# A change to a kernel

A Trainium2 kernel in raw Bass. Each change is traced through the code before it is run; then its result is given, and at the end why.

## The inputs

From the reference program:

~~~python
D_MODEL = 1024
BATCH = 1
SEQ = 256
DEPTH = 2
N_MEM = 256
POOL_WINDOWS = (2, 4, 8, 16)
N_POOL_GROUPS = 4
POOL_WIDTH = D_MODEL // 2
POOL_GROUP = POOL_WIDTH // N_POOL_GROUPS
CONV_WIDTH = D_MODEL // 2
CONV_K = 3
N_XHEADS = 4
XHEAD_DIM = D_MODEL // N_XHEADS
D_FF = 2816
N_EXPERTS = 8
TOP_K = 2
D_FF_EXPERT = 3584
EPS = 1e-6
N_DENSE = (DEPTH + 1) // 2
N_MOE = DEPTH // 2
IN_WIDTH = POOL_WIDTH + 3 * CONV_WIDTH + 2 * D_MODEL
kernel_name = "hybrid_pool_shortconv_xattn_moe"
_drawn_inputs = setup_inputs
def setup_inputs(seed: int = 0) -> dict:
    key = jax.random.key(seed)
    ks = jax.random.split(key, 32)
    f32 = jnp.float32
    def nrm(k, shape, fan_in):
        return jax.random.normal(k, shape, f32) * (fan_in ** -0.5)
    def gain(k, shape):
        return 1.0 + 0.05 * jax.random.normal(k, shape, f32)
    return {
        "x": jax.random.normal(ks[0], (BATCH, SEQ, D_MODEL), f32),
        "mem": jax.random.normal(ks[1], (BATCH, N_MEM, D_MODEL), f32),
        "g_mix": gain(ks[2], (DEPTH, D_MODEL)),
        "w_in": nrm(ks[3], (DEPTH, D_MODEL, IN_WIDTH), D_MODEL),
        "w_pool_group": nrm(ks[4], (DEPTH, N_POOL_GROUPS, POOL_GROUP, POOL_GROUP), POOL_GROUP),
        "pool_scale": gain(ks[5], (DEPTH, POOL_WIDTH)),
        "w_pool_out": nrm(ks[6], (DEPTH, POOL_WIDTH, D_MODEL), POOL_WIDTH),
        "conv_w": nrm(ks[7], (DEPTH, CONV_K, CONV_WIDTH), CONV_K),
        "w_conv_out": nrm(ks[8], (DEPTH, CONV_WIDTH, D_MODEL), CONV_WIDTH),
        "w_mix_out": nrm(ks[9], (DEPTH, D_MODEL, D_MODEL), D_MODEL),
        "g_xattn": gain(ks[10], (DEPTH, D_MODEL)),
        "g_mem": gain(ks[11], (DEPTH, D_MODEL)),
        "w_xq": nrm(ks[12], (DEPTH, D_MODEL, D_MODEL), D_MODEL),
        "w_xk": nrm(ks[13], (DEPTH, D_MODEL, D_MODEL), D_MODEL),
        "w_xv": nrm(ks[14], (DEPTH, D_MODEL, D_MODEL), D_MODEL),
        "w_xo": nrm(ks[15], (DEPTH, D_MODEL, D_MODEL), D_MODEL),
        "g_ffn": gain(ks[16], (DEPTH, D_MODEL)),
        "w_ff_gate": nrm(ks[17], (N_DENSE, D_MODEL, D_FF), D_MODEL),
        "w_ff_up": nrm(ks[18], (N_DENSE, D_MODEL, D_FF), D_MODEL),
        "w_ff_down": nrm(ks[19], (N_DENSE, D_FF, D_MODEL), D_FF),
        "w_router": nrm(ks[20], (N_MOE, D_MODEL, N_EXPERTS), D_MODEL),
        "w_e_gate": nrm(ks[21], (N_MOE, N_EXPERTS, D_MODEL, D_FF_EXPERT), D_MODEL),
        "w_e_up": nrm(ks[22], (N_MOE, N_EXPERTS, D_MODEL, D_FF_EXPERT), D_MODEL),
        "w_e_down": nrm(ks[23], (N_MOE, N_EXPERTS, D_FF_EXPERT, D_MODEL), D_FF_EXPERT),
        "g_final": gain(ks[24], (D_MODEL,)),
    }
def setup_inputs(seed=0):
    import zlib
    import numpy as np
    out = dict(_drawn_inputs(seed))
    spreads = {}
    factors = {'g_xattn': 3.273, 'g_mem': 2.887}
    for name, (base, spread) in spreads.items():
        noise = np.random.default_rng([zlib.crc32(name.encode()), seed]).standard_normal(out[name].shape)
        drawn = base * np.exp(spread * noise) if base else spread * noise
        out[name] = __import__('jax').numpy.asarray(drawn.astype(out[name].dtype))
    for name, factor in factors.items():
        out[name] = (out[name] * factor).astype(out[name].dtype)
    return out
~~~

## The kernel

This version passes the check below. Parts that the changes do not touch are left out, as marked.

~~~python
import concourse.bass as bass
from concourse import mybir
F32 = mybir.dt.float32
F32R = mybir.dt.float32r
I32 = mybir.dt.int32
ALU = mybir.AluOpType
ACT = mybir.ActivationFunctionType
AX_X = mybir.AxisListType.X
P = 128
EPS = 1e-6
UNIT = 2048
RAW = 6
SPL = 3
BIG = 3.0e38
def trunk(nc, a, out):
    SEQ, D = a["x"].shape[1:]
    DEPTH = a["w_in"].shape[0]
    NT, KD = SEQ // P, D // P
# ... lines 19 to 21 left out
    NE, DFE = a["w_e_gate"].shape[1], a["w_e_gate"].shape[3]
    NH = 4
    HD = D // NH
    C = 512
    NJ = DFE // C
    BODY = 6 * NJ
    WINDOWS = (2, 4, 8, 16)
    PAD = max(WINDOWS)
# ... lines 30 to 66 left out
    U0 = len(units)
    G_MIX, G_XATTN, G_MEM, G_FFN = (i * DEPTH * KD for i in range(4))
# ... lines 69 to 71 left out
    base = (nc.sbuf_base + 63) // 64 * 64
    at = {"top": base}
    def place(name, shape, dt, where=None):
        size = 4
        for s in shape[1:]:
            size *= s
        if where is None:
            where = at["top"]
            at["top"] += (size + 63) // 64 * 64
        return nc.alloc_sbuf_tensor_at(name, shape, dt, offset=where)
# ... lines 82 to 85 left out
    Ah = place("a_hi", [P, KD, SEQ], F32R)
    Al = place("a_lo", [P, KD, SEQ], F32R)
    Bh = place("b_hi", [P, KD, SEQ], F32R)
    Bl = place("b_lo", [P, KD, SEQ], F32R)
# ... lines 90 to 95 left out
    sc = at["top"]
    at["top"] += 32768
    ident = place("ident", [P, P], F32)
# ... lines 99 to 101 left out
    wrt = place("w_rout", [P, KD, NE], F32)
# ... lines 103 to 113 left out
    xn = place("x_norm", [P, NT, D], F32, sc)
    xm = place("mem_norm", [P, NT, D], F32, sc + 24576)
    rows = place("const_rows", [P, P], F32, sc + 8192)
    cg = place("c_gateT", [P, NG, SEQ], F32, sc)
    bg = place("b_gateT", [P, NG, SEQ], F32, sc + 4096)
    up = place("u_pool_pad", [P, NG, PAD + SEQ], F32, sc + 8192)
    s1 = place("win_sum1", [P, NG, PAD + SEQ], F32, sc + 12544)
    s2 = place("win_sum2", [P, NG, PAD + SEQ], F32, sc + 16896)
    pp = place("pooledT", [P, NG, SEQ], F32, sc + 21248)
    zc = place("conv_in_pad", [P, NG, CK - 1 + SEQ], F32, sc + 25344)
    qT = place("qT", [P, KD, SEQ], F32, sc)
    pr = place("probs", [P, NH, NT, SEQ], F32, sc + 8192)
    pT = place("probsT", [P, NH, NT, SEQ], F32, sc + 16384)
    Fh = place("ff_hi", [P, FT, SEQ], F32R, sc)
# ... lines 128 to 134 stand in the diff
        t = place(name, shape, dt, m0 + moe.off)
        n = 4
        for s in shape[1:]:
            n *= s
        moe.off += (n + 63) // 64 * 64
# ... lines 140 to 146 stand in the diff
    tri = moe("strict_upper", [P, P], F32)
    ones = moe("ones", [P, P], F32)
# ... lines 149 to 157 stand in the diff
    nvis = moe("n_visits", [P, 2], I32)
    aTh = [Mh[:, 2 * i:2 * i + 2, :].rearrange("p a b -> p (a b)").rearrange("p (f c) -> p f c", c=P) for i in range(2)]
# ... lines 160 to 167 stand in the diff
        hi_ready lo_ready unit_used sumsq_ready rstd_ready xn_ready tp_done hi_evac h_ready pads_ready u_ready b_ready
# ... lines 169 to 175 stand in the diff
    with contextlib.ExitStack() as ctx:
        ctx.enter_context(nc.sbuf_tensor("arena", [P, arena_size // 4], F32))
        ps = ctx.enter_context(nc.psum_tensor("ps", [P, 8, 512], F32))
        s = {n: ctx.enter_context(nc.semaphore(n)) for n in names}
        raw_loaded = [ctx.enter_context(nc.semaphore(f"raw_loaded{i}")) for i in range(RAW)]
        pair_free = [ctx.enter_context(nc.semaphore(f"pair_free{i}")) for i in range(3)]
        tp_free = [ctx.enter_context(nc.semaphore(f"tp_free{i}")) for i in range(2)]
        def pair(c):
            b = 2 * (c % 3)
            return ps[:, b:b + 2, :].rearrange("p a b -> p (a b)")
        def tiles_of(c, n=4):
            return pair(c)[:, 0:n * SEQ].rearrange("p (d t) -> p d t", t=SEQ)
        def bank(b):
            return ps[:, b, :]
# ... lines 190 to 209 left out
        def u_free(c):
            return c // 3 + 1
        with nc.Block() as block:
            @block.sync
            def _(sp):
# ... lines 215 to 227 left out
                sp.dma_start(wrt[:], a["w_router"][0].rearrange("(k p) e -> p k e", p=P)).then_inc(s["wrt_loaded"], 16)
                for u in range(4, U0):
                    if u == q_start[0] + 4:
                        sp.wait_ge(s["merged_ready"], 2)
# ... lines 232 to 235 left out
                sp.wait_ge(s["merged_ready"], 2 * DEPTH)
                sp.dma_start(gbc[:], a["g_ffn"][1:2, :].broadcast_to([P, D])).then_inc(s["gbc_loaded"], 16)
                def load_expert_unit(i, e, v):
# ... lines 239 to 241 left out
                    if w == "down":
                        src = a["w_e_down"][0][bass.ds(e, 1), (j * 4 + part * 2) * P:(j * 4 + part * 2 + 2) * P, :]
                        dst = t[:, :].rearrange("p (k n) -> p k n", k=2)
                    else:
                        src = a["w_e_" + w][0][bass.ds(e, 1), part * C:(part + 1) * C, j * C:(j + 1) * C]
                        dst = t[:, :].rearrange("p (k n) -> p k n", k=4)
                    sp.wait_ge(s["lo_ready"], v * BODY + (u - RAW + 1))
                    sp.dma_start(dst, src.rearrange("e (k p) n -> p (e k) n", p=P)).then_inc(raw_loaded[u % RAW], 16)
# ... lines 250 to 252 left out
                sp.wait_ge(s["visits_ready"], 1)
                visits = sp.value_load(nvis[0:1, 0:1], min_val=NE, max_val=2 * NE)
# ... lines 255 to 261 left out
            def _(pool):
                chain = [0]
                def link(ins):
                    chain[0] += 1
                    ins.then_inc(s["pool_chain"], 1)
                    pool.wait_ge(s["pool_chain"], chain[0])
                link(pool.memset(ident[:], 0.0))
                link(pool.affine_select(out=ident[:], in_=ident[:], compare_op=ALU.not_equal, fill=1.0, base=0,
                                        pattern=[[-1, P]], channel_multiplier=1))
# ... lines 271 to 275 left out
                pool.memset(rows[ROWS // 32 * 32:, :], 0.0).then_inc(s["setup_done"], 1)
                def root(n, parts):
                    pool.wait_ge(s["sumsq_ready"], parts)
                    link(pool.tensor_tensor(sst[:, n, 0, :], ss[:, n, 0, :], ss[:, n, 1, :], ALU.add))
                    link(pool.tensor_scalar(sst[:, n, 1, :], sst[:, n, 0, :], 1.0 / D, EPS, ALU.mult, ALU.add))
                    pool.tensor_tensor(rstd[:, n, :], sst[:, n, 1, :], mhalf[:], ALU.pow).then_inc(s["rstd_ready"], 1)
                def pads(u_first):
                    pool.wait_ge(s["unit_used"], u_first + 1)
# ... lines 284 to 287 left out
                pads(z_start[0])
                for n in range(2, 6):
                    root(n, 4 * n + 4)
# ... lines 291 to 304 stand in the diff
                p = At()
                def copy(dst, src, scale=1.0):
                    return act.activation(dst, src, ACT.Copy, scale=scale)
                def split_to(u):
                    while p.u <= min(u, U0 - 1):
                        n = p.u
                        act.wait_ge(raw_loaded[n % RAW], 16 * (n // RAW + 1))
                        if n >= SPL:
                            act.wait_ge(s["unit_used"], n - SPL + 1)
                        size = units[n][2] * units[n][4]
                        copy(whi[n % SPL][:, 0:size], raw[n % RAW][:, 0:size]).then_inc(s["hi_ready"], 1)
                        p.u += 1
                def sumsq(src, junk, c):
                    for t in range(NT):
                        act.activation(junk[:, t, c * C:(c + 1) * C], src[:, t, c * C:(c + 1) * C], ACT.Square,
                                       accum_out=ss[:, p.n, c, t:t + 1]).then_inc(s["sumsq_ready"], 1)
                def x_sumsq():
                    for c in range(2):
                        n = p.c - 2 + c
# ... lines 324 to 339 stand in the diff
                    act.wait_ge(s["unit_used"], ue + 1)
                mem_junk = Bl[:, :, :].rearrange("p a b -> p (a b)").rearrange("p (t d) -> p t d", t=NT)
                rows_src = [("g_mix", G_MIX), ("g_xattn", G_XATTN), ("g_mem", G_MEM), ("g_ffn", G_FFN)]
                for n, r in rows_src:
                    act.dma_start(rows[r:r + DEPTH * KD, :], a[n].rearrange("l (k p) -> (l k) p", p=P)
                                  ).then_inc(s["const_loaded"], 16)
                act.wait_ge(s["setup_done"], 1)
# ... lines 347 to 360 left out
                copy(cT[:], bank(7)[:, 0:ROWS]).then_inc(s["consts_used"], 1)
# ... lines 362 to 364 left out
                for c in range(2):
                    chunk_in(ue)
                    copy(kT[:, 4 * c:4 * c + 4, :], tiles_of(p.c)).then_inc(pair_free[p.c % 3], 1)
# ... lines 368 to 371 left out
                copy(cols(vv, 0), pair(p.c).rearrange("p (t n) -> p t n", t=NT)).then_inc(pair_free[p.c % 3], 1)
                p.c += 1
                for l in range(DEPTH):
                    ue += 2
                    chunk_in(ue)
                    copy(up[:, :, PAD:], tiles_of(p.c)).then_inc(pair_free[p.c % 3], 1)
# ... lines 378 to 380 left out
                    copy(cg[:, :, :], tiles_of(p.c)).then_inc(pair_free[p.c % 3], 1)
# ... lines 382 to 384 left out
                    copy(bg[:, :, :], tiles_of(p.c)).then_inc(pair_free[p.c % 3], 1)
                    p.c += 2
                    ue += 2
                    for i in range(4):
# ... lines 389 to 393 left out
                        if i == 1:
                            act.wait_ge(s["conv_ready"], l + 1)
                            copy(Bh[:, 4:8, :], cg[:, :, :]).then_inc(s["hi_evac"], 1)
# ... lines 397 to 428 left out
                    for h in range(NH):
                        act.wait_ge(s["max_ready"], NH * l + h + 1)
                        src = bank(2 * ((p.c + h // 2) % 3) + h % 2).rearrange("p (t m) -> p t m", t=NT)
# ... lines 432 to 436 left out
                    def probs_t(h):
                        act.wait_ge(s["tp_done"], p.q + 1)
                        copy(pT[:, h, :, :], bank(6 + p.q % 2).rearrange("p (m t) -> p m t", m=NT)
                             ).then_inc(tp_free[p.q % 2], 1)
                        p.q += 1
                    def o_hi(h):
                        act.wait_ge(s["o_done"], NH * l + h + 1)
                        src = bank(2 * ((p.c + h // 2) % 3) + h % 2).rearrange("p (d t) -> p d t", d=2)
                        copy(Ah[:, 2 * h:2 * h + 2, :], src).then_inc(s["hi_evac"], 1)
# ... lines 446 to 463 left out
                    if l == 0:
                        for c in range(2):
                            ue += 2
                            chunk_in(ue)
                            copy(kT[:, 4 * c:4 * c + 4, :], tiles_of(p.c)).then_inc(pair_free[p.c % 3], 1)
                            p.c += 1
                        evac_norm(Ah, G_FFN)
                        for f in range(2):
                            for i, (c0, n) in enumerate(FCH):
# ... lines 473 to 480 left out
                                act.wait_ge(pair_free[(p.c - 1) % 3], u_free(p.c - 1))
                                copy(Fh[:, 4 * i:4 * i + nf, :], st2[i % 2][:, 0:nf, :]).then_inc(s["hi_evac"], 1)
# ... lines 483 to 487 left out
                        ue += 2
                        chunk_in(ue)
                        copy(cols(vv, 0), pair(p.c).rearrange("p (t n) -> p t n", t=NT)).then_inc(pair_free[p.c % 3], 1)
# ... lines 491 to 502 stand in the diff
                    act.wait_ge(s["unit_used"], v * BODY + (u - SPL + 1))
                    copy(whi[u % SPL][:], raw[u % RAW][:]).then_inc(s["hi_ready"], 1)
                def gathered_hi(n):
                    act.wait_ge(s["g_done"], n)
                    copy(heh, ps[:, 2:4, :].rearrange("p a (k c) -> p (a k) c", c=P)).then_inc(s["hehi_ready"], 1)
# ... lines 508 to 523 stand in the diff
                                if j:
                                    act.wait_ge(s["act_ready"], v * NJ + j)
                                act.activation(silu_t[:], bank(2 * (j % 2)), ACT.Silu).then_inc(s["silu_ready"], 1)
# ... lines 527 to 533 stand in the diff
                chain = [0]
                def link(ins):
                    chain[0] += 1
                    ins.then_inc(s["dve_chain"], 1)
                    dve.wait_ge(s["dve_chain"], chain[0])
                def split_to(u):
                    while p.u <= min(u, U0 - 1):
# ... lines 541 to 543 left out
                        dve.tensor_tensor(wlo[n % SPL][:, 0:size], raw[n % RAW][:, 0:size],
                                          whi[n % SPL][:, 0:size].bitcast(F32), ALU.subtract).then_inc(s["lo_ready"], 1)
                        p.u += 1
                def minus(dst, src, hi):
                    return dve.tensor_tensor(dst, src, hi.bitcast(F32), ALU.subtract)
                def hi_wait():
                    p.h += 1
                    dve.wait_ge(s["hi_evac"], p.h)
                def normalize(src, dst):
                    dve.wait_ge(s["rstd_ready"], p.n + 1)
                    for t in range(NT):
                        dve.tensor_scalar(dst[:, t, :], src[:, t, :], rstd[:, p.n, t:t + 1], None, ALU.mult
                                          ).then_inc(s["xn_ready"], 1)
                    p.n += 1
                def evac_norm(dst, hi, row):
                    for kk in range(KD // 2):
                        hi_wait()
                        src = bank(6 + p.q % 2).rearrange("p (k t) -> p k t", k=2)
                        for k in range(2):
                            n = 2 * kk + k
                            ins = dve.scalar_tensor_tensor(out=dst[:, n, :], in0=src[:, k, :],
                                                           scalar=cT[:, row + n:row + n + 1],
                                                           in1=hi[:, n, :].bitcast(F32), op0=ALU.mult, op1=ALU.subtract)
                        ins.then_inc(tp_free[p.q % 2], 1)
                        p.q += 1
                def x_add(ue):
                    split_to(ue + 2)
                    dve.wait_ge(s["unit_used"], ue + 1)
# ... lines 572 to 577 left out
                def free(c):
                    return pair_free[c % 3]
                dve.wait_ge(s["setup_done"], 1)
# ... lines 581 to 593 left out
                for l in range(DEPTH):
# ... lines 595 to 605 left out
                    for g, w in enumerate(WINDOWS):
                        src = (s1, s2)[g % 2]
                        last = dve.scalar_tensor_tensor(out=pp[:, g, :], in0=src[:, g, PAD:], scalar=1.0 / w,
# ... lines 609 to 612 left out
                    for g in range(NG):
                        src = (s1, s2)[g % 2]
                        last = dve.tensor_tensor(pp[:, g, 0:PAD], src[:, g, PAD:2 * PAD], inv[:, g, :], ALU.mult)
# ... lines 616 to 628 left out
                    for j in range(CK):
                        for g in range(NG):
                            r = R_CONV + (l * CK + j) * NG + g
                            w = cT[:, r:r + 1]
                            if j == 0:
                                last = dve.tensor_scalar(cg[:, g, :], zc[:, g, 0:SEQ], w, None, ALU.mult)
                            else:
                                last = dve.scalar_tensor_tensor(out=cg[:, g, :], in0=zc[:, g, j:j + SEQ], scalar=w,
# ... lines 637 to 683 left out
                    for h in range(NH):
                        dve.wait_ge(s["scores_done"], NH * l + h + 1)
                        src = bank(2 * ((p.c + h // 2) % 3) + h % 2).rearrange("p (t m) -> p t m", t=NT)
# ... lines 687 to 699 left out
                    for h in range(NH):
                        hi_wait()
                        src = bank(2 * ((p.c + h // 2) % 3) + h % 2).rearrange("p (d t) -> p d t", d=2)
# ... lines 703 to 717 left out
                    if l == 0:
# ... lines 719 to 723 left out
                        for f in range(2):
                            for i, (c0, n) in enumerate(FCH):
# ... lines 726 to 730 left out
                                dve.wait_ge(free(p.c), u_free(p.c))
                                p.c += 1
                                dve.wait_ge(s["unit_used"], ue + 1)
                                t_ = st2[i % 2][:, 0:nf, :]
                                ins = dve.tensor_tensor(t_, t_, tiles_of(p.c, nf), ALU.mult)
                                ins.then_inc(free(p.c), 1)
                                hi_wait()
                                minus(Fl[:, 4 * i:4 * i + nf, :], t_, Fh[:, 4 * i:4 * i + nf, :]).then_inc(s["ff_ready"], 1)
# ... lines 739 to 741 left out
                                x_add(ue)
                        normalize(x, xn)
                        ue += 2
# ... lines 745 to 762 stand in the diff
                    link(last)
                    link(dve.tensor_reduce(r[:], tmp[:], AX_X, ALU.max))
                    for t in range(NT):
# ... lines 766 to 798 stand in the diff
                    ins.then_inc(s["s_ready"], 1)
                def gathered_lo(n):
                    dve.wait_ge(s["hehi_ready"], n)
                    minus(hel, ps[:, 2:4, :].rearrange("p a (k c) -> p (a k) c", c=P), heh).then_inc(s["he_ready"], 1)
                def expert_lo(i, v):
                    u = U0 + i
                    dve.wait_ge(s["hi_ready"], v * BODY + (u + 1))
                    minus(wlo[u % SPL][:], raw[u % RAW][:], whi[u % SPL][:]).then_inc(s["lo_ready"], 1)
                def act_lo(j, v):
                    dve.wait_ge(s["acthi_ready"], v * NJ + (j + 1))
                    minus(aTl[j % 2], bank(6).rearrange("p (f c) -> p f c", c=P), aTh[j % 2]).then_inc(s["actT_ready"], 1)
                def add_piece(n, v):
                    dve.wait_ge(s["sc_done"], v * 4 + (n + 1))
# ... lines 812 to 828 stand in the diff
                            if i == gu_start(j) + 5:
                                dve.wait_ge(s["unit_used"], v * BODY + (U0 + gu_start(j) + 4))
                                dve.wait_ge(s["silu_ready"], v * NJ + (j + 1))
                                dve.tensor_tensor(act_t[:], silu_t[:], bank(2 * (j % 2) + 1), ALU.mult
# ... lines 833 to 840 left out
                        if i == gu_start(3) + 5:
                            dve.wait_ge(s["ts_done"], v + 1)
                            dve.tensor_copy(ST[:], bank(7)[:, 0:SEQ])
# ... lines 844 to 850 stand in the diff
                PASSES = ((0, 0), (0, 1), (1, 0))
                def take_pair():
                    if p.c >= 3:
# ... lines 854 to 856 left out
                def chunk_t(n_units, xs, ready):
                    take_pair()
                    o = tiles_of(p.c)
                    for j in range(n_units):
# ... lines 861 to 863 left out
                        for k in range(nk):
                            ready(k0 + k)
                            for d in range(nn // P):
                                for n, (wi, xi) in enumerate(PASSES):
                                    first = j == 0 and k == 0 and n == 0
                                    last = j == n_units - 1 and k == nk - 1 and n == 2
                                    ins = pe.matmul(o[:, d, :], w[wi][:, k, d * P:(d + 1) * P], xs[xi][:, k0 + k, :],
                                                    start=first and d % 2 == 0, stop=last, skip_group_check=True)
                        ins.then_inc(s["unit_used"], 1)
                        p.u += 1
                    p.c += 1
                def chunk_n(n_units, xs, ready):
                    take_pair()
                    o = pair(p.c).rearrange("p (t n) -> p t n", t=NT)
                    for j in range(n_units):
# ... lines 879 to 888 left out
                        ins.then_inc(s["unit_used"], 1)
                        p.u += 1
                    p.c += 1
                def once(sem, value_of):
                    seen = [0]
                    def ready(k):
                        v = value_of(k)
                        if v > seen[0]:
                            pe.wait_ge(sem, v)
                            seen[0] = v
# ... lines 899 to 901 left out
                def take_bank():
                    if tpn[p.q % 2]:
                        pe.wait_ge(tp_free[p.q % 2], tpn[p.q % 2])
# ... lines 905 to 919 left out
                def normed(q0):
                    seen = set()
                    def ready(k):
                        q = q0 + k // 2
                        if q not in seen:
                            seen.add(q)
                            pe.wait_ge(tp_free[q % 2], q // 2 + 1)
# ... lines 927 to 934 left out
                ready = normed(q_mem)
# ... lines 936 to 940 left out
                for l in range(DEPTH):
                    ready = normed(q_h)
# ... lines 943 to 960 left out
                    ready = once(s["merged_ready"], lambda k: 2 * l + k // 4 + 1)
# ... lines 962 to 966 left out
                    ready = normed(q_h)
# ... lines 968 to 991 left out
                    def head_out(h):
# ... lines 993 to 995 left out
                        pe.wait_ge(tp_free[q % 2], q // 2 + 1)
# ... lines 997 to 1012 left out
                    def ready(k):
                        h = k // 2
                        if h not in seen:
                            seen.add(h)
                            c = c_o + h // 2
                            if h % 2:
                                pe.wait_ge(pair_free[c % 3], u_free(c))
                            else:
                                pe.wait_ge(s["o_ready"], NH // 2 * l + h // 2 + 1)
# ... lines 1022 to 1026 left out
                    if l == 0:
                        transposes(xm, 2, 4)
                        ready = normed(q_mem)
# ... lines 1030 to 1033 left out
                        ready = normed(q_h)
                        for f in range(2):
                            for i in range(len(FCH)):
                                chunk_t(2, XA, ready)
                                chunk_t(2, XA, already)
                            ready = already
# ... lines 1040 to 1043 left out
                        q_h = p.q
                        transposes(xn, 0, KD // 2)
                    else:
                        ready = normed(p.q)
# ... lines 1048 to 1082 stand in the diff
                        u = U0 + gu_start(j) + first + part
                        pe.wait_ge(s["lo_ready"], v * BODY + (u + 1))
                        w = [t[u % SPL][:, :].rearrange("p (k n) -> p k n", k=4) for t in (whi, wlo)]
                        for k in range(4):
                            for n, (wi, xi) in enumerate(PASSES):
                                ins = pe.matmul(o, (heh, hel)[xi][:, 4 * part + k, :], w[wi][:, k, :],
                                                start=part == 0 and k == 0 and n == 0,
                                                stop=part == 1 and k == 3 and n == 2)
                        ins.then_inc(s["unit_used"], 1)
# ... lines 1092 to 1098 left out
                def down(j, i0, v):
                    pe.wait_ge(s["actT_ready"], v * NJ + (j + 1))
                    for part in range(2):
                        u = U0 + i0 + part
                        pe.wait_ge(s["lo_ready"], v * BODY + (u + 1))
                        w = [t[u % SPL][:, :].rearrange("p (k n) -> p k n", k=2) for t in (whi, wlo)]
                        for k in range(2):
                            f = 2 * part + k
                            for c in range(2):
                                for n, (wi, xi) in enumerate(PASSES):
                                    ins = pe.matmul(bank(4 + c), (aTh, aTl)[xi][j % 2][:, f, :],
                                                    w[wi][:, k, c * C:(c + 1) * C],
                                                    start=j == 0 and f == 0 and n == 0,
                                                    stop=j == NJ - 1 and f == 3 and n == 2)
                        ins.then_inc(s["unit_used"], 1)
                def scatter(n, v):
                    t, c = n // 2, n % 2
                    for m, y in enumerate((yh, yl)):
# ... lines 1117 to 1125 stand in the diff
                        if j == 0:
                            pe.wait_ge(s["he_ready"], v + 1)
                        gate_up(j, 0, bank(2 * (j % 2)), v)
                        if j:
                            act_t_(j - 1, v)
                        gate_up(j, 2, bank(2 * (j % 2) + 1), v)
                        if j == 0:
                            pe.wait_ge(s["y_ready"], v + 1)
                            scatter(0, v)
                            scatter(1, v)
                        elif j < 3:
                            pe.wait_ge(s["xadd_done"], v * 4 + (j + 1))
                            scatter(j + 1, v)
# ... lines 1139 to 1147 stand in the diff
                            down(j - 1, gu_start(j) + 4, v)
                    act_t_(NJ - 1, v)
                    gather(v + 2)
                    down(NJ - 1, BODY - 2, v)
        with nc.Block() as block:
            @block.scalar
            def _(act):
                act.activation(yh, ps[:, 4:6, :].rearrange("p a b -> p (a b)"), ACT.Copy, scale=gc[:, 0:1]
# ... lines 1156 to 1161 left out
            def _(dve):
                dve.wait_ge(s["tail_y"], 1)
                dve.scalar_tensor_tensor(out=yl, in0=ps[:, 4:6, :].rearrange("p a b -> p (a b)"), scalar=gc[:, 0:1],
                                         in1=yh.bitcast(F32), op0=ALU.mult, op1=ALU.subtract).then_inc(s["tail_yl"], 1)
                for n in range(4):
                    dve.wait_ge(s["tail_sc"], n + 1)
                    xs = x[:, n // 2, n % 2 * C:(n % 2 + 1) * C]
                    dve.tensor_tensor(xs, xs, bank(n), ALU.add).then_inc(s["tail_x"], 1)
                dve.wait_ge(s["tail_r"], 2)
                dve.wait_ge(s["gfin_loaded"], 16)
                for t in range(NT):
                    dve.scalar_tensor_tensor(out=hg[:, t, :], in0=x[:, t, :], scalar=rstd[:, 8, t:t + 1], in1=gbc[:],
                                             op0=ALU.mult, op1=ALU.mult).then_inc(s["tail_o"], 1)
# ... lines 1175 to 1191 left out
            def _(sp):
                for t in range(NT):
                    sp.wait_ge(s["tail_o"], t + 1)
                    sp.dma_start(out[0, t * P:(t + 1) * P, :], hg[:, t, :]).then_inc(s["stored"], 16)
# ... lines 1196 to 1211 left out
~~~

## The check

Each version is built for the chip and then run in the instruction-level simulator with its race detector on. The run must end, and the outputs must be finite and agree with the reference within bounds. A version can fail by a data race, a semaphore race, a deadlock, NaN or inf, wrong values, a read of memory that it has not written, or a refusal by the build. The simulator fills memory that was never written with NaN and refuses most reads of bytes that still belong to an earlier tile.

## Change 1, to the kernel above

~~~diff
--- before.py
+++ after.py
@@ -128,7 +128,6 @@
     Fl = place("ff_lo", [P, FT, SEQ], F32R, sc + FT * SEQ * 4)
     st2 = [place(f"ff_tmp{i}", [P, 4, SEQ], F32, sc + 22528 + 4096 * i) for i in range(2)]
     hg = place("h_tok", [P, NT, D], F32, sc + 8192)
-    hTf = place("hT_full", [P, KD, SEQ], F32, sc + 16384)
     gbc = place("g_rows", [P, D], F32, sc + 24576)
     m0 = moe_top
     def moe(name, shape, dt):
@@ -140,7 +139,7 @@
         assert moe.off <= 16384
         return t
     moe.off = 0
-    S = moe("sel_tok", [P, NT, P], F32R)
+    S = moe("sel_tok", [P, NT, P], F32)
     ST = moe("sel_slot", [P, SEQ], F32R)
     gc = moe("gate_slot", [P, 1], F32)
     iota = moe("iota_slots", [P, P], F32)
@@ -149,9 +148,10 @@
     silu_t = moe("silu_tmp", [P, C], F32)
     act_t = moe("act_tok", [P, C], F32)
     rev = moe("rev_index", [P, NT, NE], F32)
-    lg = moe("logits", [P, NT, NE], F32)
     rt = [moe(f"route{i}", [P, NT, NE], F32) for i in range(6)]
     rc = [moe(f"route_c{i}", [P, NT], F32) for i in range(8)]
+    wrh = moe("w_rout_hi", [P, KD, NE], F32R)
+    wrl = moe("w_rout_lo", [P, KD, NE], F32R)
     posm = moe("rank", [P, NT, 2 * NE + 1], F32)
     gate2 = moe("gate", [P, NT, 2 * NE], F32)
     cnt = moe("count", [P, 2], F32)
@@ -160,8 +160,6 @@
     aTl = [Ml[:, 2 * i:2 * i + 2, :].rearrange("p a b -> p (a b)").rearrange("p (f c) -> p f c", c=P) for i in range(2)]
     yh = Mh[:, 4:8, :].rearrange("p a b -> p (a b)")
     yl = Ml[:, 4:8, :].rearrange("p a b -> p (a b)")
-    hth = Bh[:, :, :].rearrange("p a b -> p (a b)").rearrange("p (t d) -> p t d", t=NT)
-    htl = Bl[:, :, :].rearrange("p a b -> p (a b)").rearrange("p (t d) -> p t d", t=NT)
     heh = Ah[:, 0:4, :].rearrange("p a b -> p (a b)").rearrange("p (k c) -> p k c", c=P)
     hel = Al[:, 0:4, :].rearrange("p a b -> p (a b)").rearrange("p (k c) -> p k c", c=P)
     names = """const_loaded mem_loaded x_loaded wpg_loaded wrt_loaded gbc_loaded setup_done consts_done consts_used
@@ -169,7 +167,7 @@
         pooled_ready group_done yp_ready conv_ready yc_ready gate_ready merged_f merged_ready x_ready kv_ready q_ready
         scores_done max_ready exp_done probs_ready pT_ready o_done o_ready silu_done ff_act ff_ready mixer_read
         attn_done act_chain dve_chain pool_chain
-        hT_ready hg_ready hgh_ready htok_ready logits_done sel_ready rank_done exp2_done visits_ready zero_done
+        wrh_ready wrl_ready hg_ready logits_done hot_ready gate2_ready sel_ready rank_done exp2_done visits_ready zero_done
         t_done g_done sc_done ts_done silu_ready acthi_ready hehi_ready yhi_ready act_ready actT_ready he_ready y_ready
         xadd_done st_ready s_ready tail_y tail_yl tail_sc tail_x tail_ss tail_r tail_o gfin_loaded stored""".split()
     import contextlib
@@ -291,14 +289,16 @@
                 pads(z_start[1])
                 root(6, 28)
                 pool.wait_ge(s["merged_ready"], 2 * DEPTH)
-                link(pool.iota(iota[:, :], pattern=[[1, P]], base=0, channel_multiplier=0,
+                link(pool.iota(iota[:, :], pattern=[[1, P]], base=1, channel_multiplier=0,
                                allow_small_or_imprecise_dtypes=True))
                 link(pool.iota(rev[:, :, :], pattern=[[0, NT], [-1, NE]], base=NE, channel_multiplier=0,
                                allow_small_or_imprecise_dtypes=True))
                 link(pool.memset(ones[:], 1.0))
                 link(pool.affine_select(out=tri[:], in_=ones[:], compare_op=ALU.is_gt, fill=0.0, base=0,
                                         pattern=[[1, P]], channel_multiplier=-1))
-                pool.memset(posm[:, :, 2 * NE:2 * NE + 1], -1000.0).then_inc(s["setup_done"], 1)
+                pool.memset(ST[:].bitcast(F32), 0.0)
+                pool.memset(gc[:], 0.0)
+                pool.memset(posm[:, :, 2 * NE:2 * NE + 1], -1.0).then_inc(s["setup_done"], 1)
                 root(7, 32)
             @block.scalar
             def _(act):
@@ -324,16 +324,13 @@
                         act.wait_ge(pair_free[n % 3], u_free(n))
                         sumsq(x, xn, c)
                     p.n += 1
-                def evac_norm(dst, row, full=False):
+                def evac_norm(dst, row):
                     for kk in range(KD // 2):
                         act.wait_ge(s["tp_done"], p.q + 1)
                         src = bank(6 + p.q % 2).rearrange("p (k t) -> p k t", k=2)
                         for k in range(2):
                             ins = copy(dst[:, 2 * kk + k, :], src[:, k, :], cT[:, row + 2 * kk + k:row + 2 * kk + k + 1])
-                        if full:
-                            ins.then_inc(tp_free[p.q % 2], 1)
-                        else:
-                            ins.then_inc(s["hi_evac"], 1)
+                        ins.then_inc(s["hi_evac"], 1)
                         p.q += 1
                 def chunk_in(ue):
                     split_to(ue + 2)
@@ -491,12 +488,10 @@
                         p.c += 1
                         evac_norm(Ah, G_MIX + KD)
                     else:
-                        evac_norm(hTf, G_FFN + KD, full=True)
-                for t in range(NT):
-                    act.wait_ge(s["hg_ready"], t + 1)
-                    copy(hth[:, t, :], hg[:, t, :]).then_inc(s["hgh_ready"], 1)
-                act.wait_ge(s["sel_ready"], 1)
-                act.activation(rc[3][:], rc[2][:], ACT.Exp).then_inc(s["exp2_done"], 1)
+                        act.wait_ge(s["wrt_loaded"], 16)
+                        act.wait_ge(s["merged_ready"], 2 * DEPTH)
+                        copy(wrh[:], wrt[:]).then_inc(s["wrh_ready"], 1)
+                        evac_norm(Ah, G_FFN + KD)
                 def expert_hi(i, v):
                     u = U0 + i
                     act.wait_ge(raw_loaded[u % RAW], v * (16 * BODY // RAW) + 16 * (u // RAW + 1))
@@ -508,16 +503,11 @@
                 def act_hi(j, v):
                     act.wait_ge(s["t_done"], v * NJ + (j + 1))
                     copy(aTh[j % 2], bank(6).rearrange("p (f c) -> p f c", c=P)).then_inc(s["acthi_ready"], 1)
-                gathered_hi(1)
-                act.wait_ge(s["visits_ready"], 1)
-                visits = act.value_load(nvis[0:1, 0:1], min_val=NE, max_val=2 * NE)
-                act.wait_ge(s["zero_done"], 1)
-                with act.Fori(0, visits) as v:
-                    for i in range(BODY):
+                def visit(v, more):
+                    act.wait_ge(s["unit_used"], v * BODY + U0)
+                    copy(yh, ps[:, 4:6, :].rearrange("p a b -> p (a b)"), gc[:, 0:1]).then_inc(s["yhi_ready"], 1)
+                    for i in range(2, BODY):
                         expert_hi(i, v)
-                        if i == 1:
-                            act.wait_ge(s["unit_used"], v * BODY + U0)
-                            copy(yh, ps[:, 4:6, :].rearrange("p a b -> p (a b)"), gc[:, 0:1]).then_inc(s["yhi_ready"], 1)
                         for j in range(NJ):
                             if i == gu_start(j) + 3:
                                 act.wait_ge(s["unit_used"], v * BODY + (U0 + gu_start(j) + 2))
@@ -527,7 +517,21 @@
                                 if j:
                                     act_hi(j - 1, v)
                     act_hi(NJ - 1, v)
-                    gathered_hi(v + 2)
+                    if more:
+                        expert_hi(BODY, v)
+                        gathered_hi(v + 2)
+                        expert_hi(BODY + 1, v)
+                expert_hi(0, 0)
+                act.wait_ge(s["sel_ready"], 1)
+                act.activation(rc[3][:], rc[2][:], ACT.Exp).then_inc(s["exp2_done"], 1)
+                expert_hi(1, 0)
+                gathered_hi(1)
+                act.wait_ge(s["zero_done"], 1)
+                act.wait_ge(s["visits_ready"], 1)
+                last_visit = act.value_load(nvis[0:1, 1:2], min_val=NE - 1, max_val=2 * NE - 1)
+                with act.Fori(0, last_visit) as v:
+                    visit(v, True)
+                visit(last_visit, False)
             @block.vector
             def _(dve):
                 p = At()
@@ -745,18 +749,20 @@
                         split_to(ue + 2)
                         p.c += 1
                         evac_norm(Al, Ah, G_MIX + KD)
+                dve.wait_ge(s["setup_done"], 2)
+                dve.wait_ge(s["wrh_ready"], 1)
+                minus(wrl[:], wrt[:], wrh[:]).then_inc(s["wrl_ready"], 1)
+                for c in range(p.c - 3, p.c):
+                    dve.wait_ge(free(c), u_free(c))
+                dve.memset(ps[:, 4:6, :], 0.0).then_inc(s["zero_done"], 1)
                 dve.wait_ge(s["gbc_loaded"], 16)
                 dve.wait_ge(s["xn_ready"], 2 * p.n)
                 for t in range(NT):
                     dve.tensor_tensor(hg[:, t, :], xn[:, t, :], gbc[:, :], ALU.mult).then_inc(s["hg_ready"], 1)
-                for t in range(NT):
-                    dve.wait_ge(s["hgh_ready"], t + 1)
-                    minus(htl[:, t, :], hg[:, t, :], hth[:, t, :]).then_inc(s["htok_ready"], 1)
-                dve.wait_ge(s["setup_done"], 2)
                 dve.wait_ge(s["logits_done"], 1)
-                link(dve.tensor_copy(lg[:], bank(0)[:, 0:NT * NE].rearrange("p (t e) -> p t e", t=NT)))
+                lg = ps[:, 0:2, 0:NE]
                 def first_max(src, top, hot, tmp, r):
-                    link(dve.tensor_reduce(top[:], src[:], AX_X, ALU.max))
+                    link(dve.tensor_reduce(top[:], src, AX_X, ALU.max))
                     for t in range(NT):
                         last = dve.scalar_tensor_tensor(out=tmp[:, t, :], in0=src[:, t, :], scalar=top[:, t:t + 1],
                                                         in1=rev[:, t, :], op0=ALU.is_equal, op1=ALU.mult)
@@ -766,33 +772,10 @@
                         last = dve.tensor_scalar(hot[:, t, :], rev[:, t, :], r[:, t:t + 1], None, ALU.is_equal)
                     link(last)
                 first_max(lg, rc[0], rt[0], rt[1], rc[4])
-                link(dve.scalar_tensor_tensor(out=rt[2][:], in0=rt[0][:], scalar=-BIG, in1=lg[:], op0=ALU.mult, op1=ALU.add))
-                first_max(rt[2], rc[1], rt[3], rt[1], rc[5])
-                link(dve.tensor_tensor(rt[4][:], rt[0][:], rt[3][:], ALU.add))
+                link(dve.scalar_tensor_tensor(out=rt[2][:], in0=rt[0][:], scalar=-BIG, in1=lg, op0=ALU.mult, op1=ALU.add))
+                first_max(rt[2][:], rc[1], rt[3], rt[1], rc[5])
+                dve.tensor_tensor(rt[4][:], rt[0][:], rt[3][:], ALU.add).then_inc(s["hot_ready"], 1)
                 dve.tensor_tensor(rc[2][:], rc[1][:], rc[0][:], ALU.subtract).then_inc(s["sel_ready"], 1)
-                dve.wait_ge(s["exp2_done"], 1)
-                link(dve.tensor_scalar(rc[4][:], rc[3][:], 1.0, None, ALU.add))
-                link(dve.reciprocal(rc[5][:], rc[4][:]))
-                link(dve.tensor_tensor(rc[6][:], rc[3][:], rc[5][:], ALU.mult))
-                for t in range(NT):
-                    last = dve.tensor_scalar(rt[5][:, t, :], rt[3][:, t, :], rc[6][:, t:t + 1], None, ALU.mult)
-                link(last)
-                for t in range(NT):
-                    last = dve.scalar_tensor_tensor(out=gate2[:, t, 0:NE], in0=rt[0][:, t, :], scalar=rc[5][:, t:t + 1],
-                                                    in1=rt[5][:, t, :], op0=ALU.mult, op1=ALU.add)
-                link(last)
-                link(dve.tensor_copy(gate2[:, :, NE:2 * NE], gate2[:, :, 0:NE]))
-                dve.wait_ge(s["rank_done"], 1)
-                rk = bank(1)[:, 0:NT * NE].rearrange("p (t e) -> p t e", t=NT)
-                link(dve.scalar_tensor_tensor(out=rt[1][:], in0=rk, scalar=1.0, in1=rt[4][:], op0=ALU.add, op1=ALU.mult))
-                link(dve.tensor_scalar(posm[:, :, 0:NE], rt[1][:], -1.0, None, ALU.add))
-                link(dve.tensor_scalar(posm[:, :, NE:2 * NE], rt[1][:], -1.0 - P, None, ALU.add))
-                link(dve.tensor_reduce(cnt[:, 0:1], bank(1)[:, NT * NE:(NT + 1) * NE], AX_X, ALU.max))
-                link(dve.tensor_scalar(cnt[:, 1:2], cnt[:, 0:1], float(P), float(NE), ALU.is_gt, ALU.mult))
-                link(dve.tensor_scalar(nvis[:, 0:1], cnt[:, 1:2], float(NE), None, ALU.add))
-                link(dve.tensor_scalar(nvis[:, 1:2], cnt[:, 0:1], float(P), 1.0, ALU.is_gt, ALU.add))
-                dve.memset(ST[:].bitcast(F32), 0.0)
-                dve.memset(gc[:], 0.0).then_inc(s["visits_ready"], 1)
                 def select(col):
                     for t in range(NT):
                         ins = dve.tensor_scalar(S[:, t, :], iota[:], posm[:, t, col], None, ALU.is_equal)
@@ -812,17 +795,13 @@
                     t, c = n // 2, n % 2
                     xs = x[:, t, c * C:(c + 1) * C]
                     dve.tensor_tensor(xs, xs, bank(6 if n == 0 else 7), ALU.add).then_inc(s["xadd_done"], 1)
-                select(slice(0, 1))
-                gathered_lo(1)
-                visits = dve.value_load(nvis[0:1, 0:1], min_val=NE, max_val=2 * NE)
-                with dve.Fori(0, visits) as v:
-                    for i in range(BODY):
+                def visit(v, more):
+                    dve.wait_ge(s["yhi_ready"], v + 1)
+                    dve.scalar_tensor_tensor(out=yl, in0=ps[:, 4:6, :].rearrange("p a b -> p (a b)"),
+                                             scalar=gc[:, 0:1], in1=yh.bitcast(F32), op0=ALU.mult,
+                                             op1=ALU.subtract).then_inc(s["y_ready"], 1)
+                    for i in range(2, BODY):
                         expert_lo(i, v)
-                        if i == 1:
-                            dve.wait_ge(s["yhi_ready"], v + 1)
-                            dve.scalar_tensor_tensor(out=yl, in0=ps[:, 4:6, :].rearrange("p a b -> p (a b)"),
-                                                     scalar=gc[:, 0:1], in1=yh.bitcast(F32), op0=ALU.mult,
-                                                     op1=ALU.subtract).then_inc(s["y_ready"], 1)
                         for j in range(NJ):
                             if j and i == gu_start(j) + 3:
                                 act_lo(j - 1, v)
@@ -844,7 +823,40 @@
                             dve.tensor_copy(gc[:], bank(7)[:, SEQ:SEQ + 1]).then_inc(s["st_ready"], 1)
                             select(bass.ds(v + 1, 1))
                     act_lo(NJ - 1, v)
-                    gathered_lo(v + 2)
+                    if more:
+                        expert_lo(BODY, v)
+                        gathered_lo(v + 2)
+                        expert_lo(BODY + 1, v)
+                expert_lo(0, 0)
+                dve.wait_ge(s["rank_done"], 1)
+                rk = bank(2)[:, 0:NT * NE].rearrange("p (t e) -> p t e", t=NT)
+                link(dve.scalar_tensor_tensor(out=posm[:, :, 0:NE], in0=rk, scalar=1.0, in1=rt[4][:], op0=ALU.add,
+                                              op1=ALU.mult))
+                select(slice(0, 1))
+                dve.tensor_scalar(posm[:, :, NE:2 * NE], posm[:, :, 0:NE], -float(P), None, ALU.add)
+                link(dve.tensor_reduce(cnt[:, 0:1], bank(2)[:, NT * NE:(NT + 1) * NE], AX_X, ALU.max))
+                link(dve.tensor_scalar(cnt[:, 1:2], cnt[:, 0:1], float(P), float(NE), ALU.is_gt, ALU.mult))
+                dve.tensor_scalar(nvis[:, 0:1], cnt[:, 1:2], float(NE), None, ALU.add)
+                dve.tensor_scalar(nvis[:, 1:2], cnt[:, 1:2], float(NE - 1), None, ALU.add).then_inc(s["visits_ready"], 1)
+                dve.wait_ge(s["exp2_done"], 1)
+                link(dve.tensor_scalar(rc[4][:], rc[3][:], 1.0, None, ALU.add))
+                link(dve.reciprocal(rc[5][:], rc[4][:]))
+                link(dve.tensor_tensor(rc[6][:], rc[3][:], rc[5][:], ALU.mult))
+                for t in range(NT):
+                    last = dve.tensor_scalar(rt[5][:, t, :], rt[3][:, t, :], rc[6][:, t:t + 1], None, ALU.mult)
+                link(last)
+                for t in range(NT):
+                    last = dve.scalar_tensor_tensor(out=gate2[:, t, 0:NE], in0=rt[0][:, t, :], scalar=rc[5][:, t:t + 1],
+                                                    in1=rt[5][:, t, :], op0=ALU.mult, op1=ALU.add)
+                link(last)
+                dve.tensor_copy(gate2[:, :, NE:2 * NE], gate2[:, :, 0:NE]).then_inc(s["gate2_ready"], 1)
+                expert_lo(1, 0)
+                gathered_lo(1)
+                dve.wait_ge(s["visits_ready"], 1)
+                last_visit = dve.value_load(nvis[0:1, 1:2], min_val=NE - 1, max_val=2 * NE - 1)
+                with dve.Fori(0, last_visit) as v:
+                    visit(v, True)
+                visit(last_visit, False)
             @block.tensor
             def _(pe):
                 p = At()
@@ -1048,35 +1060,29 @@
                         transposes(xn, 0, KD // 2)
                 for c in range(p.c - 3, p.c):
                     pe.wait_ge(pair_free[c % 3], c // 3 + 1)
-                pe.wait_ge(s["wrt_loaded"], 16)
-                for t in range(NT):
-                    for k in range(KD):
-                        if t == 0:
-                            ready(k)
-                        ins = pe.matmul(bank(0)[:, t * NE:(t + 1) * NE], hTf[:, k, t * P:(t + 1) * P], wrt[:, k, :],
-                                        start=k == 0, stop=k == KD - 1)
+                pe.wait_ge(s["wrl_ready"], 1)
+                for k in range(KD):
+                    ready(k)
+                    for t in range(NT):
+                        for n, (wi, xi) in enumerate(PASSES):
+                            ins = pe.matmul(bank(t)[:, 0:NE], (Ah, Al)[xi][:, k, t * P:(t + 1) * P],
+                                            (wrh, wrl)[wi][:, k, :], start=k == 0 and n == 0,
+                                            stop=k == KD - 1 and n == 2)
                 ins.then_inc(s["logits_done"], 1)
-                pe.wait_ge(s["sel_ready"], 1)
+                pe.wait_ge(s["hot_ready"], 1)
                 sel = rt[4]
-                pe.matmul(bank(1)[:, 0:NE], tri[:], sel[:, 0, :], start=True, stop=True)
-                pe.matmul(bank(1)[:, NE:2 * NE], ones[:], sel[:, 0, :], start=True, stop=False)
-                pe.matmul(bank(1)[:, NE:2 * NE], tri[:], sel[:, 1, :], start=False, stop=True)
-                pe.matmul(bank(1)[:, 2 * NE:3 * NE], ones[:], sel[:, 0, :], start=True, stop=False)
-                pe.matmul(bank(1)[:, 2 * NE:3 * NE], ones[:], sel[:, 1, :], start=False, stop=True
+                pe.matmul(bank(2)[:, 0:NE], tri[:], sel[:, 0, :], start=True, stop=True)
+                pe.matmul(bank(2)[:, NE:2 * NE], ones[:], sel[:, 0, :], start=True, stop=False)
+                pe.matmul(bank(2)[:, NE:2 * NE], tri[:], sel[:, 1, :], start=False, stop=True)
+                pe.matmul(bank(2)[:, 2 * NE:3 * NE], ones[:], sel[:, 0, :], start=True, stop=False)
+                pe.matmul(bank(2)[:, 2 * NE:3 * NE], ones[:], sel[:, 1, :], start=False, stop=True
                           ).then_inc(s["rank_done"], 1)
-                pe.wait_ge(s["visits_ready"], 1)
-                for b in (4, 5):
-                    for n in range(2):
-                        ins = pe.matmul(bank(b)[:, n * SEQ:(n + 1) * SEQ], ST[:, 0:P], ST[:, :], start=True, stop=True)
-                ins.then_inc(s["zero_done"], 1)
                 def gather(n):
                     pe.wait_ge(s["s_ready"], n)
                     for k in range(KD):
                         o = bank(2 + k // 4)[:, (k % 4) * P:(k % 4 + 1) * P]
                         for t in range(NT):
-                            for m, h in enumerate((hth, htl)):
-                                ins = pe.matmul(o, h[:, t, k * P:(k + 1) * P], S[:, t, :], start=t == 0 and m == 0,
-                                                stop=t == NT - 1 and m == 1)
+                            ins = pe.matmul(o, hg[:, t, k * P:(k + 1) * P], S[:, t, :], start=t == 0, stop=t == NT - 1)
                     ins.then_inc(s["g_done"], 1)
                 def gate_up(j, first, o, v):
                     for part in range(2):
@@ -1117,9 +1123,11 @@
                         ins = pe.matmul(bank(6 if n == 0 else 7), ST[:, t * P:(t + 1) * P], y[:, c * C:(c + 1) * C],
                                         start=m == 0, stop=m == 1)
                     ins.then_inc(s["sc_done"], 1)
-                for t in range(NT):
-                    pe.wait_ge(s["htok_ready"], t + 1)
+                pe.wait_ge(s["hg_ready"], NT)
                 gather(1)
+                pe.wait_ge(s["zero_done"], 1)
+                pe.wait_ge(s["gate2_ready"], 1)
+                pe.wait_ge(s["visits_ready"], 1)
                 visits = pe.value_load(nvis[0:1, 0:1], min_val=NE, max_val=2 * NE)
                 with pe.Fori(0, visits) as v:
                     for j in range(NJ):
@@ -1139,9 +1147,9 @@
                         elif j == 3:
                             pe.wait_ge(s["xadd_done"], v * 4 + 4)
                             for t in range(NT):
-                                pe.transpose(bank(7)[:, t * P:(t + 1) * P], S[:, t, :].bitcast(F32), ident[:])
+                                pe.transpose(bank(7)[:, t * P:(t + 1) * P], S[:, t, :], ident[:])
                             for t in range(NT):
-                                ins = pe.matmul(bank(7)[:, SEQ:SEQ + 1], S[:, t, :].bitcast(F32),
+                                ins = pe.matmul(bank(7)[:, SEQ:SEQ + 1], S[:, t, :],
                                                 gate2[:, t, bass.ds(v, 1)], start=t == 0, stop=t == NT - 1)
                             ins.then_inc(s["ts_done"], 1)
                         if j:
~~~

### Trace

1. The diff, hunk by hunk.
   - `hTf` (8 KiB at `sc + 16384`) goes.
   - `S` changes from F32R to F32.
   - `lg` leaves SBUF; `wrh` and `wrl` (F32R, [P, KD, NE]) join the moe area.
   - The views `hth` and `htl` over `Bh` and `Bl` go.
   - Semaphores: `hT_ready hgh_ready htok_ready` go; `wrh_ready wrl_ready hot_ready gate2_ready` come.
   - Pool: iota base 1, zeroing of `ST` and `gc`, sentinel -1.
   - ACT `evac_norm` loses `full`, so it always increments `hi_evac`; the l == 1 branch becomes a `wrh` copy plus `evac_norm(Ah, G_FFN + KD)`.
   - ACT visit loop: the last visit is peeled, and units 0 and 1 of the next visit move into the current one.
   - DVE: `wrl`, a memset of banks 4 and 5, `lg` as a PSUM view of banks 0 and 1, routing reordered, same peel.
   - PE: logits from `Ah`/`Al` and `wrh`/`wrl` in banks 0 and 1, ranks in bank 2, one-pass gather from `hg`, zeroing matmuls gone, new waits.

2. Moe space. With D 1024, KD is 8 and NT is 2. `S` 1024, `ST` 1024, `gc` 64, three [P, P] tiles 1536, `silu_t` and `act_t` 4096, `rev` 64, `rt` 384, `rc` 512, `wrh` and `wrl` 512, `posm` 192, `gate2` 128, `cnt` and `nvis` 128. That is about 9.7 KB against `assert moe.off <= 16384`, so the assert holds.

3. Rank encoding. Iota now counts 1 to 128. `posm` is (rank + 1) * selected, so an unselected token gets 0 and matches no slot. The second half subtracts 128, giving -128 for unselected tokens and 1 upward for rank 128. The sentinel -1 matches nothing. The encodings agree.

4. `wrh` and `wrl`. ACT waits `wrt_loaded` 16 and `merged_ready` 2*DEPTH before `copy(wrh[:], wrt[:]).then_inc(s["wrh_ready"], 1)`. DVE waits `wrh_ready` 1 and subtracts, incrementing `wrl_ready`. PE waits `wrl_ready` before the logits. Both operands have a writer and a wait.

5. ACT `evac_norm` at l == 1. Does each evacuated bank still get released? Before, `full=True` put `then_inc(tp_free[p.q % 2], 1)` on the ACT copy itself, so DVE had no part in this evacuation. Now the increment is `ins.then_inc(s["hi_evac"], 1)`. The only printed DVE partner is its own `evac_norm(dst, hi, row)`: `hi_wait()`, two `scalar_tensor_tensor` instructions into the low part, then `ins.then_inc(tp_free[p.q % 2], 1)`. A matching DVE call `evac_norm(Al, Ah, G_FFN + KD)` is therefore needed at l == 1.

6. Search for that call. In the DVE hunk `evac_norm(Al, Ah, G_MIX + KD)` sits at the indentation of the `if l == 0:` body. The next lines, at function level, are `dve.wait_ge(s["setup_done"], 2)`, the `wrh_ready` wait, `minus(wrl...)`, the memset, `hg`, and then `dve.wait_ge(s["logits_done"], 1)`. No else branch and no further `evac_norm` appear.

   Could an omitted DVE line make it? Omitted lines are identical before and after the change. In the passing version ACT gave no `hi_evac` for this normalization, so an unseen DVE call would have called `hi_wait()` four times with no increments to meet it, shifting every count. The passing version cannot hold it, and the hunk offsets (+4 before and at `-745 +749`) leave no hidden insertion between them.

7. Consequence on PE. The l == 1 branch is `ready = normed(p.q)` followed by `transposes(xn, 0, KD // 2)`, four transposes q0 to q0+3 alternating between banks 6 and 7. The body of `transposes` is left out, but `take_bank` shows `pe.wait_ge(tp_free[p.q % 2], tpn[p.q % 2])`. If it is called per transpose, q0+2 needs the release of q0, which nothing gives. Even if all four transposes issued, `ready(0)` executes `pe.wait_ge(tp_free[q % 2], q // 2 + 1)` with q = q0. The needed value is one above all earlier releases of that bank. The logits loop calls `ready(k)` for every k, so PE stops there at the latest.

8. Other engines. ACT copies kk = 0 and 1 into `Ah`, raising `hi_evac` by 2; at kk = 2 it waits `tp_done`, which PE cannot raise if it is stopped in the transposes. If it does get through all four, ACT goes on to `expert_hi(0, 0)` and then to `sel_ready`, which DVE gives after `logits_done`. DVE passes `wrh_ready`, the memset and `hg`, then waits `logits_done`, which PE posts only after the logits loop. Can any other instruction raise `tp_free`? ACT's `probs_t` does, but all its calls belong to the attention before this point and are already counted in q. Nothing later does before the visits. PE, DVE and ACT wait in a ring; Pool and SP end their work or wait on `sumsq_ready`, `lo_ready` or `visits_ready`.

9. Does the missing call also leave bad data? `Al` would hold an older low part when PE reads `(Ah, Al)[xi]`, but that read follows `ready(k)` and is never reached.

10. Anything failing earlier? The memset `dve.memset(ps[:, 4:6, :], 0.0)` follows waits on `free(c)` for the last three pairs, and the transposes use banks 6 and 7, so no bank is shared. `hg` is at `sc + 8192`, as before, written after `gbc_loaded` and `xn_ready`. The `wrh` copy waits `merged_ready`, the same gate that Pool uses for its moe tiles. The Pool memsets of `ST` and `gc` touch SBUF only, legal for GpSimd.

11. Operands at build. `S` and `hg` are both F32 in `gather`. `lg` in `first_max` is a single PSUM input; in the `rt[2]` line `rt[0]` is SBUF and `lg` PSUM, so the Trainium skill's limit of one PSUM tensor input per VectorE instruction (PSUM page) is kept. `select(slice(0, 1))` gives a [P, 1] scalar as before.

12. The peeled loop. BODY is 42, a multiple of RAW 6 and SPL 3, so `expert_hi(BODY, v)` waits `raw_loaded` v*112 + 16*(u // 6 + 1), which equals the next visit's unit 0. The counts line up.

13. Forecast. The build has no visible cause to refuse. The l == 1 feed-forward normalization moved its bank release from ACT to a DVE step that does not exist, so `tp_free` never reaches the value PE waits for, on every schedule. No earlier race or bad read was found. The expected first failure is a hang, with PE on `tp_free` and DVE on `logits_done`.

Verdict before the run: it deadlocks (chance of passing: 4 in 100).

### Result

The version deadlocked.

~~~text
DeadlockException: Deadlock detected!
simulate(): machine quiescent with 37 timeline(s) still parked — deadlock:
  core 0 I-1687: parked on SemWait { wait: SyncWait { sync_type: semaphore, id: 115, ant_name: Some("tp_done"), wait_mode: sem_ge_imm, wait_value: Some(39), wait_reg: None }, receive_overhead_ns: 8 }
  core 0 I-2910: parked on SemWait { wait: SyncWait { sync_type: semaphore, id: 150, ant_name: Some("logits_done"), wait_mode: sem_ge_imm, wait_value: Some(1), wait_reg: None }, receive_overhead_ns: 7 }
[cut]
~~~

## Trying a fix

Steps 5 to 8 found this fault. `tp_done` 39 is ACT's wait at q = 38, kk = 2 of `evac_norm(Ah, G_FFN + KD)`, after two unreleased banks; `logits_done` 1 is DVE's. PE's line is cut. DVE must supply the matching low-part evacuation and bank releases.

~~~diff
--- before.py
+++ after.py
@@ -750,4 +750,6 @@
                         p.c += 1
                         evac_norm(Al, Ah, G_MIX + KD)
+                    else:
+                        evac_norm(Al, Ah, G_FFN + KD)
                 dve.wait_ge(s["setup_done"], 2)
                 dve.wait_ge(s["wrh_ready"], 1)
~~~

The new else branch consumes ACT's four `hi_evac` increments, writes the low half that the logits read, and releases each bank twice, so PE can finish the transposes and logits. The arena is unchanged. Bank parity rests on the DVE count `p.q`, which left-out lines likely keep in step. The remaining risk is a second fault in the reordered routing or the peeled visits, which never ran; their printed counts agree, so a pass is expected. Chance of passing: 87 in 100.

The patched version failed with a data race.

~~~text
PsumBankConflict: PSUM bank conflict (core 0): PE WRITE(ps) and the earlier DVE READ(ps) both use PSUM bank 2, partitions 0-31, and nothing orders them: the earlier instruction is DVE instruction #374 and engine PE is only synchronized with DVE instructions through #372. Two engines may not access one 2048-byte PSUM bank within the same 32-partition quadrant at the same time, reads included and whether or not their bytes overlap (here partitions 0-127 on DVE and 0-127 on PE): the bank is one single-ported RAM per partition and the hardware does not arbitrate. On trn2 the NEFF runs to completion and NRT reports TRAINIUM_NC_ERROR_TYPE_PSUM_COLLISION (NRT_EXEC_COMPLETED_WITH_ERR, code 1004), a colliding read can return corrupted data and a colliding Activation or DVE write is mostly dropped; measured for every pairing of a PE write, an Activation read or write and a DVE read or write in one block, clean across quadrants and across banks. Order the two with a semaphore wait, or put them on different banks. (neuron-cc's scheduler fences such pairs, in a pass concourse does not run; Tile s
~~~

### A second try, on top of the first

The first fault is gone: the run now gets past the logits, and a second fault that the hang hid shows. PE writes PSUM bank 2 while DVE instruction #374 reads it, and PE is synchronized with DVE only through #372. After the `posm` line, `select(slice(0, 1))` raises `s_ready`, likely at #372; the second-half `posm` line is then #373 and `link(dve.tensor_reduce(cnt[:, 0:1], bank(2)...` is #374. `gather(1)` waits only for `s_ready` 1 and `hg_ready` before it writes banks 2 and 3. The change moved the ranks into bank 2 and put that reduce after the selection. A repair must finish both rank reads before `s_ready`. Moving the linked reduce ahead of `select` does so in one place. The memset of banks 4 and 5 and the logits' banks 0 and 1 are fenced.

~~~diff
--- before.py
+++ after.py
@@ -835,7 +835,7 @@
                 link(dve.scalar_tensor_tensor(out=posm[:, :, 0:NE], in0=rk, scalar=1.0, in1=rt[4][:], op0=ALU.add,
                                               op1=ALU.mult))
+                link(dve.tensor_reduce(cnt[:, 0:1], bank(2)[:, NT * NE:(NT + 1) * NE], AX_X, ALU.max))
                 select(slice(0, 1))
                 dve.tensor_scalar(posm[:, :, NE:2 * NE], posm[:, :, 0:NE], -float(P), None, ALU.add)
-                link(dve.tensor_reduce(cnt[:, 0:1], bank(2)[:, NT * NE:(NT + 1) * NE], AX_X, ALU.max))
                 link(dve.tensor_scalar(cnt[:, 1:2], cnt[:, 0:1], float(P), float(NE), ALU.is_gt, ALU.mult))
                 dve.tensor_scalar(nvis[:, 0:1], cnt[:, 1:2], float(NE), None, ALU.add)
~~~

Both DVE reads of bank 2 now finish before the selection raises `s_ready`, so the gather's write is ordered after them. The reduce needs only the ranks, and `cnt` is read later in the same linked chain, so no value or count changes. Gate and up products reach banks 0 and 1 only after `visits_ready`. The peeled visits have still not run, which leaves some risk of a further hidden fault, but their printed waits agree. Chance of passing: 83 in 100.

The patched version passed the check.

The run confirms both patches together; the patched version was not run on a chip. The second cures the bank race: both rank reads now finish before `s_ready`. It gives up part of the early selection, which now waits for the linked reduce. Putting the ranks in bank 1 would also serve, since `hot_ready` follows the logits reads and PE waits `visits_ready` before writing that bank again. So the second try's "must" is too strong: finishing both reads before `s_ready` is one repair, not the only one. The first try's q = 38 follows from the wait value 39; that it is kk = 2 of the last normalization rests partly on left-out lines.

## Why change 1 failed

The deciding rule of the hang comes from the code: no instruction makes the awaited increment. Before the change, ACT's `full=True` path released each transpose bank itself. A chip would hang as well; the Trainium skill's page on hangs lists unsatisfiable semaphore waits as a cause (not run).

The second rule is the Trainium skill's, on its PSUM page: two engines may not access one bank in the same quadrant at once, reads included. A semaphore covers only reads that complete before its increment. Earlier, the ranks lay in bank 1, outside the gather's banks 2 and 3, and their reduce preceded `select(slice(0, 1))`.

The trace in hindsight. Step 6 decided the hang: it noticed that DVE has no low-part call for the last normalization, and ruled out an unseen one because the passing version gave it no `hi_evac` to consume. Step 5 supplied the lost `tp_free` release.

One remark is false: step 8 says that PE, DVE and ACT wait in a ring. ACT and DVE wait on PE, but no printed instruction that either has left raises `tp_free`, so PE waits for an increment that is missing altogether, as step 13 says.

Recounted: the moe area is 9664 bytes, BODY is 6 * 7 = 42, and 16 * 42 // 6 is 112. Step 7 left open whether `take_bank` runs for each transpose, since the body of `transposes` is left out; the message fits PE stopping at the third transpose, as step 8's first branch said. Step 8's remark on where Pool and SP end rests partly on left-out lines.

The trace missed the second fault, which the hang hid. Step 1 lists the ranks' move to bank 2, and step 10 checks banks only for the memset and the transposes; no step sets the gather's writes against the rank reads left after `select(slice(0, 1))`.

To carry over. When a change switches a producer from a path that frees a buffer itself to one that hands the freeing to another engine, find that engine's matching call for this very use, and count the increments against the next wait. When it moves data to another bank, or a read to the other side of an increment, check that each reader finishes before the increment that lets the next writer in.
